# A change to a kernel

A Trainium2 kernel in raw Bass. Each change is traced through the code before it is run; then its result is given, and at the end why.

## The inputs

From the reference program:

~~~python
D_MODEL = 1024
BATCH = 1
SEQ = 256
DEPTH = 2
N_A_LAYERS = DEPTH // 2
N_B_LAYERS = DEPTH - N_A_LAYERS
A_CHUNK = 128
A_GROUPS = 8
A_WIDTH = 2 * D_MODEL
A_GROUP_DIM = A_WIDTH // A_GROUPS
B_HEADS = 16
B_HEAD_DIM = D_MODEL // B_HEADS
B_BLOCK = 256
B_TOPK = 3
B_QCHUNK = 32
N_EXPERTS = 64
TOP_K = 8
N_GROUPS = 8
TOPK_GROUPS = 4
EXPERT_DIM = 256
SHARED_DIM = 256
ROUTED_SCALE = 2.5
MOE_ROW_BLOCK = 128
RMS_EPS = 1e-6
LN_EPS = 1e-5
NEG_INF = -1e30
POOL_GROUPS = 4
POOL_GROUP_DIM = 128
POOL_WIDTH = POOL_GROUPS * POOL_GROUP_DIM
POOL_WINDOWS = (2, 4, 8, 16)
LRU_HEADS = 10
LRU_HEAD_DIM = 128
LRU_WIDTH = LRU_HEADS * LRU_HEAD_DIM
CONV_WIDTH = 4
LRU_C = 8.0
D_FF = 2816
EPS = 1e-6
IN_WIDTH = POOL_WIDTH + 2 * LRU_WIDTH + 2 * D_MODEL
_drawn_inputs = setup_inputs
def setup_inputs(seed=0):
    out = dict(first_inputs(seed))
    for name, value in second_inputs(seed + 1).items():
        if name != "x":
            out[name + "_2"] = value
    return out
def setup_inputs(seed=0):
    import zlib
    import numpy as np
    out = dict(_drawn_inputs(seed))
    spreads = {}
    factors = {'norm_mix': 8.0,
     'norm_ffn': 2.809,
     'a_b_in': 8.0,
     'a_ln_g': 8.0,
     'a_ln_b': 8.0,
     'a_b_s': 8.0,
     'kv_norm': 8.0,
     'kv_ada_b': 8.0,
     'norm_ffn1_2': 4.689,
     'norm_mix_2': 3.841,
     'pool_b_2': 54.765,
     'conv_b_2': 3.251,
     'lru_b_a_2': 48.228,
     'lru_b_x_2': 24.067,
     'norm_ffn2_2': 5.632,
     'final_norm_2': 8.777}
    for name, (base, spread) in spreads.items():
        noise = np.random.default_rng([zlib.crc32(name.encode()), seed]).standard_normal(out[name].shape)
        drawn = base * np.exp(spread * noise) if base else spread * noise
        out[name] = __import__('jax').numpy.asarray(drawn.astype(out[name].dtype))
    for name, factor in factors.items():
        out[name] = (out[name] * factor).astype(out[name].dtype)
    return out
~~~

## The kernel

This version passes the check below. Parts that the changes do not touch are left out, as marked.

~~~python
import math
from contextlib import ExitStack
import concourse.bass as bass
from concourse import mybir
F32 = mybir.dt.float32
F32R = mybir.dt.float32r
U32 = mybir.dt.uint32
I32 = mybir.dt.int32
ALU = mybir.AluOpType
ACT = mybir.ActivationFunctionType
AX = mybir.AxisListType
P = 128
D = 1024
K = D // P
S = 256
# ... lines 16 to 30 left out
OVER = 38
# ... lines 32 to 46 left out
GROUPS_PER_TURN = 4
# ... lines 48 to 71 left out
def moe_units():
    quarters = {"T": 4, "M": 2, "L": 1, "O": 1}
    places = {"T": list(range(TOPS)), "M": list(range(TOPS, TOPS + MIDS)), "L": list(range(TOPS + MIDS, E))}
    over = list(range(OVER))
# ... lines 76 to 80 left out
    for kind in kinds:
        unit, at = [], 0
        for c in kind:
            width = quarters[c] * QUARTER
            if c == "O":
                unit.append(("over", over.pop(0), at, width))
# ... lines 87 to 90 left out
        assert at == P
        units.append(tuple(unit))
    assert not over and not any(places.values())
    return units, order
MOE, PLACE_OF = moe_units()
NP = len(MOE)
BATCHES = NP // 2
OVER_PAIR = {blk[1]: p for p, unit in enumerate(MOE) for blk in unit if blk[0] == "over"}
# ... lines 99 to 104 left out
assert len(GRANULES) % BASE_RING == 0
# ... lines 106 to 119 left out
def m_order(m):
    seq = ["rank", "turnr", "index", "g0_3", "prefix", "turnw", "over", "S0"]
# ... lines 122 to 129 left out
class Books:
    def __init__(self):
        self.n = {}
        self.at = {}
    def book(self, what, key, count=1):
        self.at[what, key] = self.n.get(what, 0)
        self.n[what] = self.at[what, key] + count
    def own(self, bk, key, count=1):
        self.book(bk, key, count)
        self.book("own" + bk, key, count)
    def pair(self, key, count, own=True):
        book = self.own if own else self.book
        book("G", key, (count + 1) // 2)
        book("U", key, count // 2)
    def norm(self, n):
        for bk in "GUBM":
            if n not in GAINED_NORMS:
                self.own(bk, "norm_" + NORMS[n])
            elif bk in "BM":
                self.book(bk, "norm_" + NORMS[n])
    def row(self, key):
        for bk in "MB":
            self.own(bk, "row_" + key)
    def swiglu(self, key, groups):
        self.book("unit", key, 3 * groups)
        self.book("down", key, groups)
# ... lines 156 to 162 stand in the diff
    before = [who for i in sorted(SCALED_BY) if i < n for who in SCALED_BY[i]]
    return sum(by in who for who in before + list(SCALED_BY[n][:t + 1]))
def qkv_bank(f):
    return ("Y", 0) if f == 0 else (pair_bank(f), f // 2 - (f % 2 == 0))
def gate_bank(hd):
    return "UG"[hd % 2]
def book_all():
    b = Books()
    b.norm(0)
    b.book("Y", "ada_first")
    b.book("B", "gm_in1")
    b.own("B", "ws")
    b.own("M", "ws")
    b.book("unit", "gm", GM_UNITS)
    b.book("down", "gm", CHUNK_GROUPS)
    b.book("half", "gm", 3)
# ... lines 179 to 182 left out
    for m in range(2):
        b.norm(1 + 2 * m)
        key = f"moe{m}"
# ... lines 186 to 188 left out
        for f, bk in enumerate("UGB"):
# ... lines 190 to 192 left out
        b.book("G", key + "pairs", NP)
        for p in range(NP):
            if p // 2 + 1 < BATCHES:
                b.own("U", f"{key}g{p // 2 + 1}_{2 * (p % 2) + 1}")
            b.own("U", f"{key}down{p}")
        b.own("B", key + "pairs", NP)
        b.book("half", key, 3)
        if m == 0:
            b.norm(2)
            b.book("half", "at", 3)
            b.book("unit", "at", 16)
            b.book("down", "at", 4)
            for bk, count in (("Y", 1), ("G", 5), ("U", 6)):
                b.book(bk, "qkv", count)
            b.book("M", "ada_at", 2)
            b.book("B", "ada_at")
            for bk, count in (("G", PAIRS), ("U", PAIRS), ("B", PAIRS // 2), ("M", PAIRS // 2)):
                b.own(bk, "heads", count)
            b.row("at")
    for l in range(LAYERS):
        b.norm(5 + 3 * l)
        b.swiglu(f"ffn1_{l}", FF_UNITS)
        b.book("half", f"ffn1_{l}", 3)
        b.norm(6 + 3 * l)
        b.book("unit", f"mix_{l}", IN_UNITS + 8 + POOL_UNITS + LRU_UNITS + 4)
        b.book("down", f"mix_{l}", 2 + 5 + 4)
        b.pair(f"in_{l}", IN_FIRST, own=False)
        b.book("B", f"in1_{l}")
        for bk in "MB":
            b.own(bk, f"pool_{l}")
        b.pair(f"gates_{l}", LH)
        for f in range(IN_FIRST, IN_UNITS):
            b.book(pair_bank(f), f"in_{l}_{f}")
        b.book("Y", f"gl_{l}")
        b.book("half", f"lru_{l}", 3)
        b.book("half", f"mix_{l}", 3)
        for bk in "GUBM":
            b.book(bk, f"gp_{l}")
            b.book(bk, f"yp_{l}")
        for bk in "GUBM":
            b.book("own" + bk, f"turned_{l}")
            b.book(bk, f"turned_{l}", 0)
        b.norm(7 + 3 * l)
        b.swiglu(f"ffn2_{l}", FF_UNITS)
        b.book("half", f"ffn2_{l}", 3)
    return b
def swiglu_order(groups):
    order = [("gate", 0), ("up", 0)]
    for n in range(1, groups):
        order += [("gate", n), ("up", n), ("down", n - 1)]
    return order + [("down", groups - 1)]
# ... lines 244 to 252 left out
def build(nc, A, out):
    b = book_all()
    with ExitStack() as ctx:
        place = {}
        def sb(name, shape, dt=F32):
            t = ctx.enter_context(nc.sbuf_tensor(name, shape, dt))
            place[name] = nc.sbuf_base - 4 * math.prod(shape[1:])
            return t
        def over(name, home, at, shape, dt=F32):
            return nc.alloc_sbuf_tensor_at(name, shape, dt, offset=place[home] + 4 * at)
        def sem(name):
            return ctx.enter_context(nc.semaphore(name))
# ... lines 265 to 272 stand in the diff
        h = sb("h", [P, K, S])
        arena = sb("arena", [P, 16448])
        ident = sb("ident", [P, P])
        ones = sb("ones", [P, P])
        mask = sb("mask", [P, KEYS])
        diag = sb("diag", [P, TT, P])
        swi = sb("swi", [P, 4, S])
        silu, hidden = swi[:, 0:2, :], swi[:, 2:4, :]
# ... lines 281 to 285 left out
        before = sb("before", [P, P])
# ... lines 287 to 295 left out
        gated_select = [diag, over("gated_select1", "turned_rank", 0, [P, TT, P])]
# ... lines 297 to 316 left out
        bank = {
            "Y": ctx.enter_context(nc.psum_tensor("Y", [P, TT, D], F32)),
            "G": ctx.enter_context(nc.psum_tensor("G", [P, 2, S], F32)),
            "U": ctx.enter_context(nc.psum_tensor("U", [P, 2, S], F32)),
            "B": ctx.enter_context(nc.psum_tensor("B", [P, 2, S], F32)),
            "M": ctx.enter_context(nc.psum_tensor("M", [P, 2, S], F32)),
# ... lines 323 to 339 left out
        bv_parts = [over("bv_hi", "arena", 6400, [CHUNK_GROUPS, W], F32R), over("bv_lo", "arena", 6656, [CHUNK_GROUPS, W], F32R)]
        bs = wt[0:CHUNK_GROUPS, 0:P]
        bs_parts = [over("bs_hi", "turned_rank", 0, [CHUNK_GROUPS, P], F32R), over("bs_lo", "turned_rank", P, [CHUNK_GROUPS, P], F32R)]
        unit_row = over("unit_row", "arena", 14336, [CHUNK_GROUPS, CHUNK_GROUPS, P], F32R)
        group_hi = over("group_hi", "arena", 10240, [P, 2, TT, W], F32R)
        group_lo = over("group_lo", "arena", 11264, [P, 2, TT, W], F32R)
        wst_parts = [over("wst_hi", "arena", 13312, [P, CHUNK_GROUPS, P], F32R), over("wst_lo", "h", 0, [P, CHUNK_GROUPS, P], F32R)]
# ... lines 347 to 435 left out
        def turned_chunk(n, k):
            if n not in GAINED_NORMS:
                return bank["GUBM"[k // 2]][:, k % 2, :]
            if k % 4 < 2:
                return bank["BM"[k % 4]][:, k // 4, :]
# ... lines 441 to 452 left out
        unit_done = sem("unit_done")
# ... lines 454 to 463 left out
        rows_ready = sem("rows_ready")
# ... lines 465 to 477 left out
        drained = {n: sem("drained" + n) for n in "YGUBM"}
# ... lines 479 to 506 left out
        xr_round = sem("xr_round")
        xr_ready = sem("xr_ready")
        select_ready = sem("select_ready")
        gated_ready = sem("gated_ready")
        base_in = [sem(f"base_in{i}") for i in range(BASE_RING)]
        over_wide_in = [sem(f"over_wide_in{i}") for i in range(OVER_WIDES)]
        over_down_in = [sem(f"over_down_in{i}") for i in range(2)]
# ... lines 514 to 519 stand in the diff
        h_round = sem("h_round")
        shared_first = sem("shared_first")
        gv_ready = sem("gv_ready")
        bias_round = sem("bias_round")
        bias_ready = sem("bias_ready")
        group_round = sem("group_round")
        group_ready = sem("group_ready")
# ... lines 527 to 546 left out
        def arrival(n, turn=0):
            at = order.index(("unit", n)) if n < GM_UNITS else n + RINGED
            return at % RING, turn * (16 * PER_TURN // RING) + 16 * (at // RING + 1)
        def wait_done(eng, n, turn=0):
            eng.wait_ge(unit_done, turn * PER_TURN + (n + 1))
        def wait_full(eng, bk, key, i=0):
# ... lines 553 to 555 left out
        def wait_drained(eng, bk, key, i=0):
            eng.wait_ge(drained[bk], i + (b.at[bk, key] + 1))
        def wait_pair_drained(eng, key, f):
            wait_drained(eng, pair_bank(f), key, f // 2)
        def wait_free(eng, bk, key, i=0):
            n = i + b.at[bk, key]
            if not (isinstance(n, int) and n == 0):
                eng.wait_ge(drained[bk], n)
# ... lines 564 to 580 left out
        for at, name in ((2, "norm_ffn"), (5, "norm_ffn1_2"), (7, "norm_mix_2"), (9, "norm_ffn2_2")):
# ... lines 582 to 602 left out
        def view_a(unit):
            return unit.rearrange("p (k n) -> p k n", k=K)
# ... lines 605 to 607 left out
        def _(eng):
# ... lines 609 to 626 left out
            def wait_eaten(m, g):
# ... lines 628 to 632 left out
                else:
                    wait_full(eng, "B", f"moe{m}pairs", p)
# ... lines 635 to 655 left out
            def load(src, wide, n=None, turn=0):
# ... lines 657 to 667 left out
                eng.dma_start(view_a(dst) if wide == K else view_b(dst), src).then_inc(landed[slot], 16)
# ... lines 669 to 697 left out
            for m in range(2):
# ... lines 699 to 717 left out
                def load_granule(g):
# ... lines 719 to 722 left out
                    place = PLACE_OF[e]
# ... lines 724 to 781 left out
        def _(eng):
# ... lines 783 to 825 left out
            for m in range(LAYERS):
# ... lines 827 to 836 left out
                def load_over_down(j):
                    if j >= 2:
                        wait_full(eng, "B", f"moe{m}pairs", OVER_PAIR[j - 2])
# ... lines 840 to 855 left out
        def _(eng):
            rounded, squared = [0], [0]
            def next_hi(count=1, turn=0):
                for _ in range(count):
                    n = rounded[0]
                    rounded[0] += 1
                    if n >= b.n["unit"]:
                        continue
                    slot, landing = arrival(n, turn)
                    eng.wait_ge(landed[slot], landing)
                    if n >= SPLIT:
                        eng.wait_ge(unit_done, turn * PER_TURN + (n - SPLIT + 1))
                    eng.activation(part_hi[:, n % SPLIT, :], ring[:, slot, :], ACT.Copy).then_inc(hi_ready, 1)
# ... lines 869 to 899 left out
            def gained_out(n, gain):
                i = GAINED_NORMS.index(n)
                for k in range(K):
# ... lines 903 to 906 left out
                    eng.activation(h_hi[:, k, :], turned_chunk(n, k), ACT.Identity, scale=gain[:, k:k + 1]).then_inc(out_round, 1)
            def chunks_out(n, hi, gain, shift):
                use = 0 if n == 0 else 1
                for k in range(K):
# ... lines 911 to 922 left out
                    eng.activation(hi[:, k, :], h_out[:, k, :], ACT.Copy).then_inc(chunk_round, 1)
            def vec(v):
                return ada[:, v * K:(v + 1) * K]
            def experts(m):
# ... lines 927 to 935 left out
                def y_round_out(p):
                    for half, bk in enumerate("UB"):
                        wait_full(eng, "U", f"{key}down{p}") if half == 0 else wait_full(eng, "B", key + "pairs", p)
# ... lines 939 to 944 left out
                for p in range(NP):
# ... lines 946 to 955 left out
                    if m == 1 and p == ROW_PAIRS[1] + 1:
                        eng.dma_start(final_row, A["final_norm"].partition_broadcast(P)).then_inc(final_in, 16)
                    eng.activation(swi[:, p % 2, :], bank["G"][:, 0, :], ACT.Silu).then_inc(silu_ready, 1)
                    if nb < BATCHES:
                        gather_out(nb, f)
                        gather_out(nb, f + 1, "U")
# ... lines 962 to 980 stand in the diff
                silu_group(key, 1)
                with eng.Fori(0, turns) as i:
                    for g in range(GROUPS_PER_TURN):
                        silu_group(key, 2 + g, i)
                rounded[0] += (turns - 1) * PER_TURN
                for n in range(2 + turns * GROUPS_PER_TURN, groups):
# ... lines 987 to 990 left out
            eng.activation(cact[:], cvec[:], ACT.Silu).then_inc(cact_ready, 1)
# ... lines 992 to 1000 left out
            next_hi()
            eng.wait_ge(coef_ready, 1)
            chunks_out(0, h_hi, coef[:, 0], vec(0))
            next_hi(SPLIT - 1)
# ... lines 1005 to 1011 left out
            for f in range(16):
                bk = "B" if f == 1 else pair_bank(f)
                wait_done(eng, b.at["unit", "gm"] + f)
                if f == 0:
                    for t, half_bk in enumerate("GU"):
                        eng.activation(vtok[:, t, 0:W], bank[half_bk][:, 0, :], ACT.Gelu_apprx_tanh).then_inc(drained[half_bk], 1)
                elif f < 8:
# ... lines 1019 to 1034 left out
                next_hi()
            for g in range(CHUNK_GROUPS - 1):
                if g + 2 < CHUNK_GROUPS:
                    group_out(g + 2)
                next_hi()
            for m in range(2):
                norm_squares(1 + 2 * m)
                eng.wait_ge(coef_ready, 2 + 3 * m)
                for q, bk in enumerate("GU"):
# ... lines 1044 to 1049 left out
                for q, bk in enumerate("GUBM"):
                    wait_drained(eng, bk, "norm_" + NORMS[1 + 2 * m])
                    part = slice(2 * q, 2 * q + 2)
                    eng.activation(h_hi[:, part, :], h_out[:, part, :], ACT.Copy).then_inc(h_round, 1)
                next_hi()
# ... lines 1055 to 1064 left out
                eng.activation(silu, bank["G"][:], ACT.Silu).then_inc(drained["G"], 1)
# ... lines 1066 to 1121 left out
            for l in range(LAYERS):
# ... lines 1123 to 1135 left out
                def projected(f, more=True):
# ... lines 1137 to 1149 left out
                    if more:
                        next_hi()
# ... lines 1152 to 1161 left out
                next_hi()
# ... lines 1163 to 1174 left out
                for q in range(4):
                    wait_done(eng, unit + IN_UNITS + q)
                    next_hi()
                for j, bk in enumerate("GUBM"):
                    eng.activation(quarter(gpool, j), spread(j), ACT.Sigmoid).then_inc(drained[bk], 1)
                for q in range(4):
                    wait_done(eng, unit + IN_UNITS + 4 + q)
                    next_hi()
# ... lines 1183 to 1189 left out
                next_hi(POOL_UNITS + LRU_UNITS + 4 - 1)
# ... lines 1191 to 1194 left out
                next_hi()
# ... lines 1196 to 1198 left out
        def _(eng):
            mm = eng.matmul
# ... lines 1201 to 1203 left out
            def exact(out, w, x, start, stop, **more):
                mm(out, lhsT=w[0], rhs=x[0], start=start, stop=False, **more)
                mm(out, lhsT=w[0], rhs=x[1], start=False, stop=False, **more)
                return mm(out, lhsT=w[1], rhs=x[0], start=False, stop=stop, **more)
            def up_matmuls(parts, bk, stride2, ready=None, h_parts=(h_hi, h_lo), between=None):
                hi, lo = h_parts
                u = [view_a(p) for p in parts]
                for c in range(2):
                    cs = slice(c, None, 2) if stride2 else slice(c * P, (c + 1) * P)
                    for k in range(K):
                        if ready is not None and c == 0:
                            eng.wait_ge(h_ready, ready + k // 2 + 1)
                        last = exact(bank[bk][:, c, :], [v[:, k, cs] for v in u], (hi[:, k, :], lo[:, k, :]),
                                     k == 0, k == K - 1)
# ... lines 1218 to 1223 stand in the diff
                for k in range(K):
                    if k in (4, 5):
                        wait_drained(eng, "BM"[k - 4], "norm_" + norm)
                    else:
                        eng.wait_ge(lo_early, at + (k + 1 if k < 4 else k - 1))
                    for c, bk in enumerate("GU"):
                        cs = slice(c, None, 2) if stride2 else slice(c * P, (c + 1) * P)
                        last = exact(bank[bk][:, 0, :], [v[:, k, cs] for v in u], (h_hi[:, k, :], h_lo[:, k, :]),
                                     k == 0, k == K - 1)
                last.then_inc(unit_done, 1)
            def first_rows_unit(parts, row, bias_parts):
                u = [view_a(p) for p in parts]
                for bk in "GU":
                    for i, v in enumerate(bias_parts):
                        mm(bank[bk][:, 0, :], lhsT=row, rhs=v[:], start=(i == 0), stop=False)
                for k in range(K):
                    eng.wait_ge(chunk_ready, k + 1)
                    for t, bk in enumerate("GU"):
                        ts = slice(t * P, (t + 1) * P)
                        last = exact(bank[bk][:, 0, :], (h_hi[:, k, ts], h_lo[:, k, ts]), [v[:, k, :] for v in u], False, k == K - 1)
                last.then_inc(unit_done, 1)
            def rows_matmuls(parts, bk, bias=None, h_parts=(h_hi, h_lo)):
                hi, lo = h_parts
                u = [view_a(p) for p in parts]
                for t in range(TT):
                    ts = slice(t * P, (t + 1) * P)
                    if bias is not None:
                        row, bias_parts = bias
                        for i, v in enumerate(bias_parts):
                            mm(bank[bk][:, t, :], lhsT=row, rhs=v[:], start=(i == 0), stop=False)
                    for k in range(K):
                        last = exact(bank[bk][:, t, :], (hi[:, k, ts], lo[:, k, ts]), [v[:, k, :] for v in u],
                                     bias is None and k == 0, k == K - 1)
                last.then_inc(unit_done, 1)
            def down_matmuls(parts, rows, first, end, to=None, halves=False, frees=None):
                u = [view_b(p) for p in parts]
                for t in range(TT):
                    ts = slice(t * P, (t + 1) * P)
                    for half in range(2):
# ... lines 1263 to 1266 left out
                        for c in range(2):
                            hi, lo = rows(c)
                            last = exact(o, (hi[:, ts], lo[:, ts]), [v[:, c, hs] for v in u], first and c == 0, end and c == 1)
                        if halves == "each" and (t, half) != (1, 1):
                            last.then_inc(half_done, 1)
                last.then_inc(unit_done, 1)
            def split_rows(n, turn=0):
                eng.wait_ge(rows_ready, turn * GROUPS_PER_TURN + (n + 1))
                return lambda c: (rows_hi[:, n % 2, c, :], rows_lo[:, n % 2, c, :])
            def h_rows(q):
                return lambda c: (h_hi[:, 2 * q + c, :], h_lo[:, 2 * q + c, :])
            def norm_turn(n):
                for t in range(TT):
# ... lines 1280 to 1283 left out
                    for q in range(4):
                        bk = ("BM", "GUBM")[n not in GAINED_NORMS][q:q + 1]
# ... lines 1286 to 1289 left out
                            last = eng.transpose(turned_chunk(n, k)[:, t * P:(t + 1) * P], scaled[:, t, k::K], ident[:])
                        if t == 1:
                            last.then_inc(bank_turned if n in GAINED_NORMS else filled[bk], 1)
            def swiglu(key, groups, ready):
                unit0 = b.at["unit", key]
                def up_first():
# ... lines 1296 to 1308 stand in the diff
                def group(n, turn=0):
                    up_part(n, turn)
                    down_part(n - 1, turn)
                up_first()
                group(1)
                turns = (groups - 2) // GROUPS_PER_TURN
                with eng.Fori(0, turns) as i:
                    for g in range(GROUPS_PER_TURN):
                        group(2 + g, i)
                for n in range(2 + turns * GROUPS_PER_TURN, groups):
                    group(n)
                down_part(groups - 1, end=True)
            def keep_busy(bk, key, count):
                wait_free(eng, bk, key)
                for _ in range(count):
                    mm(bank[bk][:].rearrange("p a s -> p (a s)"), lhsT=y_hi[:, 0:P], rhs=y_hi[:, 0:HALF], start=True, stop=True)
            def experts(m, ready):
                key, pairs = f"moe{m}", f"moe{m}pairs"
                unit0 = b.at["unit", key]
                odd = b.at["down", key] % 2
# ... lines 1329 to 1334 left out
                def landed_wide(p, tile, half):
                    kind, n, _, _ = MOE[p][tile]
                    if kind == "over":
# ... lines 1338 to 1341 left out
                def landed_down(p, tile):
                    kind, n, _, _ = MOE[p][tile]
                    if kind == "over":
# ... lines 1345 to 1347 left out
                def shared_down(rows, parts, n):
                    t, half = n // 2, n % 2
                    ts, hs = slice(t * P, (t + 1) * P), slice(half * HALF, (half + 1) * HALF)
                    u = [view_b(v) for v in parts]
                    for c in range(2):
                        hi, lo = rows(c)
                        last = exact(Y[:, t, hs], (hi[:, ts], lo[:, ts]), [v[:, c, hs] for v in u], c == 0, False)
                    if n == 3:
                        last.then_inc(unit_done, 1)
                def shared_rows(c):
                    if c == 0:
                        eng.wait_ge(shared_first, m + 1)
                    else:
                        eng.wait_ge(rows_ready, b.at["down", key] + 1)
                    return rows_hi[:, odd, c, :], rows_lo[:, odd, c, :]
                def ranks():
# ... lines 1364 to 1366 left out
                    mm(Mf[:, 0, 0:E], lhsT=before[:], rhs=taken[:, 0, :], start=True, stop=True, skip_group_check=True)
                    mm(Mf[:, 0, E:2 * E], lhsT=ones[:], rhs=taken[:, 0, :], start=True, stop=False, skip_group_check=True)
                    mm(Mf[:, 0, E:2 * E], lhsT=before[:], rhs=taken[:, 1, :], start=False, stop=True, skip_group_check=True)
                    for t in range(TT):
                        mm(Mf[0:E, 1, 0:1], lhsT=taken[:, t, :], rhs=ones[:, 0:1], start=(t == 0), stop=(t == 1),
                           skip_group_check=True)
                    for t in range(TT):
                        last = mm(Mf[0:E, 1, E:2 * E], lhsT=ones[:, 0:E], rhs=taken[:, t, :], start=(t == 0), stop=(t == 1),
                                  skip_group_check=True)
# ... lines 1376 to 1402 left out
                def over_tables():
                    eng.wait_ge(pick_ready, m + 1)
                    wait_drained(eng, "M", key + "turnw")
                    wait_free(eng, "M", key + "over")
# ... lines 1407 to 1414 left out
                    mm(Mf_row[:, at:at + OVER], lhsT=expert_row[:], rhs=owner[:, E:], start=True, stop=True,
                       skip_group_check=True).then_inc(filled["M"], 1)
                def first_gather():
# ... lines 1418 to 1420 left out
                    for t in range(TT):
                        eng.wait_ge(xr_ready, TT * m + t + 1)
                        for f, bk in enumerate("UGBM"):
                            for c in range(2):
                                k = 2 * f + c
                                rhs = select[:, (1 + odd) % 2, t, :]
                                mm(bank[bk][:, c, :], lhsT=xr_hi[:, t, k, :], rhs=rhs, start=(t == 0 and c == 0), stop=False,
                                   skip_group_check=True)
                                last = mm(bank[bk][:, c, :], lhsT=xr_lo[:, t, k, :], rhs=rhs, start=False, stop=(t == 1),
                                          skip_group_check=True)
# ... lines 1431 to 1449 left out
                def up(p, ks):
                    if ks[0] == 0:
                        if p:
                            wait_drained(eng, "U" if p > 1 else "M", f"{key}g{p // 2}_3")
                        wait_free(eng, "G", pairs, p)
                    for k in ks:
# ... lines 1456 to 1459 left out
                        for tile, first, width in column_tiles(p):
                            at = (p % 2) * P + first
                            last = mm(bank["G"][first:first + width], lhsT=gathered[p // 2 % 2][:, k, at:at + width],
                                      rhs=units[tile][:, :, k % (K // 2), :], start=(k == 0), stop=(k == K - 1),
                                      skip_group_check=True)
# ... lines 1465 to 1468 left out
                def turn_hidden(p):
                    wait_drained(eng, "G", pairs, p)
# ... lines 1471 to 1474 left out
                def down(p):
                    wait_drained(eng, "M", f"{key}T{p}")
                    u = [landed_down(p, tile) for tile in range(len(MOE[p]))]
                    for half, bk in enumerate("UB"):
                        wait_free(eng, "U", f"{key}down{p}") if half == 0 else wait_free(eng, "B", pairs, p)
                        for c in range(2):
                            for tile, first, width in column_tiles(p):
                                rows = slice(first, first + width)
                                last = mm(bank[bk][rows].rearrange("p a s -> p (a s)"),
                                          lhsT=turned_hidden[:, p % 2, c, rows],
                                          rhs=u[tile][:, c, half * HALF:(half + 1) * HALF], start=(c == 0), stop=(c == 1),
                                          skip_group_check=True)
                        last.then_inc(filled[bk], 1)
                def scatter(p, t, half):
                    wait_drained(eng, "U", f"{key}down{p}") if half == 0 else wait_drained(eng, "B", pairs, p)
# ... lines 1490 to 1497 left out
                def gain_row_half(half):
# ... lines 1499 to 1501 left out
                    mm(Mf[:].rearrange("p a s -> p (a s)"), lhsT=ones[:], rhs=part, start=True, stop=True).then_inc(filled["M"], 1)
# ... lines 1503 to 1517 left out
                for q, bk in enumerate("GU"):
                    parts = wait_unit(unit0 + q)
# ... lines 1520 to 1522 left out
                parts = wait_unit(unit0 + 2)
# ... lines 1524 to 1628 left out
            for n in range(GM_UNITS):
                if n < 16:
                    parts = wait_unit(n)
# ... lines 1632 to 1637 left out
                    if n == 1:
                        wait_free(eng, "B", "gm_in1")
# ... lines 1640 to 1658 left out
            for m in range(2):
# ... lines 1660 to 1688 left out
                def first_queries(parts):
# ... lines 1690 to 1695 left out
                    last.then_inc(unit_done, 1)
                for f in range(12):
                    parts = wait_unit(at0 + f)
# ... lines 1699 to 1728 left out
                def values(pair):
# ... lines 1730 to 1733 left out
                    for t in range(TT):
                        for head in range(2):
                            rows = slice(DH * head, DH * head + DH)
                            at = (2 * pair + head) * DH
                            last = mm(bank[bk][rows, 0, t * P:S], lhsT=va[:, t, at:at + DH],
                                      rhs=pt[:, pair % 2, head, 2 * t * P:(2 + t) * P], start=(t == 0), stop=(t == 1),
                                      skip_group_check=True)
# ... lines 1741 to 1748 left out
                for q in range(4):
                    if q == 3:
                        row_fill("at", gain_diag)
                    down_matmuls(wait_unit(at0 + 12 + q), split_rows(b.at["down", "at"] + q), q == 0, q == 3,
                                 halves="each" if q == 3 else False)
            for l in range(LAYERS):
# ... lines 1755 to 1758 left out
                for f in range(IN_UNITS):
                    parts = wait_unit(unit + f)
# ... lines 1761 to 1765 left out
                    if f == 1:
                        wait_free(eng, "B", f"in1_{l}")
# ... lines 1768 to 1792 left out
                down = b.at["down", f"mix_{l}"]
                for q in range(POOL_UNITS):
                    down_matmuls(wait_unit(unit + 20 + q), split_rows(down + q), q == 0, q == POOL_UNITS - 1, spread,
                                 frees=f"yp_{l}")
                wait_drained(eng, "Y", f"gl_{l}")
                for q in range(LRU_UNITS):
                    down_matmuls(wait_unit(unit + 22 + q), split_rows(down + 2 + q), q == 0, q == LRU_UNITS - 1,
# ... lines 1800 to 1809 left out
                def first_split(c):
                    if c == 0:
                        eng.wait_ge(first_rows, l + 1)
                    else:
                        eng.wait_ge(rows_ready, down + 7 + 1)
                    return rows_hi[:, (down + 7) % 2, c, :], rows_lo[:, (down + 7) % 2, c, :]
                for q in range(4):
                    down_matmuls(wait_unit(unit + 27 + q), split_rows(down + 7 + q) if q else first_split, q == 0, q == 3,
# ... lines 1818 to 1821 left out
        def _(eng):
# ... lines 1823 to 1861 left out
            def split(src, n, read=None, turn=0):
                if read is not None:
                    wait_done(eng, read, turn)
                hi = rows_hi[:, n % 2]
                eng.tensor_copy(hi, src).then_inc(rows_round, 1)
                eng.wait_ge(rows_round, turn * GROUPS_PER_TURN + (n + 1))
                eng.tensor_tensor(rows_lo[:, n % 2], src, hi.bitcast(F32), ALU.subtract).then_inc(rows_ready, 1)
            def split_first(src, n, read):
                wait_done(eng, read)
                hi, lo = rows_hi[:, n % 2], rows_lo[:, n % 2]
                link(eng.tensor_copy(hi[:, 0, :], src[:, 0, :]))
                eng.tensor_tensor(lo[:, 0, :], src[:, 0, :], hi[:, 0, :].bitcast(F32), ALU.subtract).then_inc(first_rows, 1)
                eng.tensor_copy(hi[:, 1, :], src[:, 1, :]).then_inc(rows_round, 1)
                eng.wait_ge(rows_round, n + 1)
                eng.tensor_tensor(lo[:, 1, :], src[:, 1, :], hi[:, 1, :].bitcast(F32), ALU.subtract).then_inc(rows_ready, 1)
            def chunks_rest(n, hi, lo, gain, shift):
                use = 0 if n == 0 else 1
                for first in (0, 4):
# ... lines 1880 to 1884 left out
                    for k in range(first, first + 4):
                        eng.wait_ge(chunk_round, K * use + k + 1)
                        eng.tensor_tensor(lo[:, k, :], h_out[:, k, :], hi[:, k, :].bitcast(F32), ALU.subtract).then_inc(chunk_ready, 1)
            def split_h(src, key, hi=h_hi, lo=h_lo):
                halves = []
                for q, bk in enumerate("GUBM"):
                    part = slice(2 * q, 2 * q + 2)
                    wait_drained(eng, bk, key)
                    halves.append(mark(eng.tensor_copy(hi[:, part, :], src[:, part, :])))
                    lo_h(src, q, halves, hi, lo)
            def lo_h(src, q, halves, hi, lo):
                part = slice(2 * q, 2 * q + 2)
                eng.wait_ge(dve_step, halves[q])
                eng.tensor_tensor(lo[:, part, :], src[:, part, :], hi[:, part, :].bitcast(F32), ALU.subtract)\
# ... lines 1899 to 1909 left out
            def gained_rest(n, gain):
                for k in range(K):
                    eng.wait_ge(out_round, K * GAINED_NORMS.index(n) + k + 1)
                    eng.scalar_tensor_tensor(out=h_lo[:, k, :], in0=turned_chunk(n, k), scalar=gain[:, k:k + 1],
                                             in1=h_hi[:, k, :].bitcast(F32), op0=ALU.mult, op1=ALU.subtract)\
                       .then_inc({4: drained["B"], 5: drained["M"]}.get(k, lo_early), 1)
# ... lines 1916 to 1944 left out
                    if i < 3:
                        eng.wait_ge(half_done, b.at["half", key] + i + 1)
                    else:
                        norm_scale(norm, (0,))
                        wait_done(eng, last_unit)
                    add_half(t, half, gain, row)
# ... lines 1951 to 1967 stand in the diff
                turns = (groups - 2) // GROUPS_PER_TURN
                hidden_group(key, 1)
                with eng.Fori(0, turns) as i:
                    for g in range(GROUPS_PER_TURN):
                        hidden_group(key, 2 + g, i)
                split_off[0] += (turns - 1) * PER_TURN
                for n in range(2 + turns * GROUPS_PER_TURN, groups):
# ... lines 1975 to 1987 left out
            def experts(m):
                key, pairs = f"moe{m}", f"moe{m}pairs"
                odd = b.at["down", key] % 2
# ... lines 1991 to 2008 left out
                def rank_experts():
# ... lines 2010 to 2016 left out
                    link(eng.tensor_reduce(place_of, keys[:, 1, :], AX.X, ALU.add))
# ... lines 2018 to 2020 left out
                    eng.tensor_copy(turned_rank[:], Mf[0:E, 0, :]).then_inc(drained["M"], 1)
# ... lines 2022 to 2028 left out
                def over_blocks():
# ... lines 2030 to 2032 left out
                    eng.tensor_reduce(wanted, need[:, 0:8], AX.X, ALU.add)
                    link(eng.tensor_reduce(given, need[:, 8:12], AX.X, ALU.add))
# ... lines 2035 to 2037 left out
                def tables_out(p):
                    wait_full(eng, "M", f"{key}S{p}")
                    eng.tensor_reduce(slot_gate[:, p % 2:p % 2 + 1], Mf[:, 0, :], AX.X, ALU.max)
# ... lines 2041 to 2051 left out
                    eng.tensor_copy(wt[:], Mf[0:E, 0, :]).then_inc(drained["M"], 1)
                def over_tables_out():
                    wait_full(eng, "M", key + "over")
# ... lines 2055 to 2060 left out
                    wait_drained(eng, "M", key + "over")
                def gated_hidden(p):
                    eng.wait_ge(silu_ready, NP * m + p + 1)
                    wait_drained(eng, "M", f"{key}S{p}")
                    eng.scalar_tensor_tensor(out=swi[:, 2 + p % 2, :], in0=bank["G"][:, 1, :], scalar=slot_gate[:, p % 2:p % 2 + 1],
                                             in1=swi[:, p % 2, :], op0=ALU.mult, op1=ALU.mult).then_inc(drained["G"], 1)
# ... lines 2067 to 2084 left out
                    eng.tensor_copy(late_row, Mf[:].rearrange("p a s -> p (a s)")).then_inc(drained["M"], 1)
# ... lines 2086 to 2091 left out
                wait_drained(eng, "G", key)
                wait_done(eng, b.at["unit", key] + 1)
                eng.wait_ge(rows_ready, b.at["down", key])
                hi, lo = rows_hi[:, odd], rows_lo[:, odd]
                link(eng.tensor_tensor(hidden[:, 0, :], silu[:, 0, :], bank["U"][:, 0, :], ALU.mult))
                link(eng.tensor_copy(hi[:, 0, :], hidden[:, 0, :]))
                eng.tensor_tensor(lo[:, 0, :], hidden[:, 0, :], hi[:, 0, :].bitcast(F32), ALU.subtract).then_inc(shared_first, 1)
# ... lines 2099 to 2103 left out
                eng.tensor_tensor(hidden[:, 1, :], silu[:, 1, :], bank["U"][:, 1, :], ALU.mult).then_inc(drained["U"], 1)
                wait_drained(eng, "U", key)
                eng.tensor_copy(hi[:, 1, :], hidden[:, 1, :]).then_inc(rows_round, 1)
                eng.wait_ge(rows_round, b.at["down", key] + 1)
                eng.tensor_tensor(lo[:, 1, :], hidden[:, 1, :], hi[:, 1, :].bitcast(F32), ALU.subtract).then_inc(rows_ready, 1)
# ... lines 2109 to 2120 left out
                eng.tensor_copy(blocks_to, Mf[0:E, 0, 0:1]).then_inc(drained["M"], 1)
# ... lines 2122 to 2211 left out
            def moments(n):
                wait_pair_drained(eng, "gm_in", 2 * n)
                if n == 0:
                    wait_drained(eng, "B", "gm_in1")
# ... lines 2216 to 2224 left out
            for f, bk in enumerate("BM"):
                wait_full(eng, bk, "ws")
                hi, lo = [w[:, 4 * f:4 * f + 4, :] for w in wst_parts]
# ... lines 2228 to 2277 left out
            for m in range(2):
# ... lines 2279 to 2390 left out
                for q in range(4):
                    wait_drained(eng, "B", "heads", q)
# ... lines 2393 to 2410 left out
            for l in range(LAYERS):
# ... lines 2412 to 2428 left out
                wait_drained(eng, "B", f"in1_{l}")
# ... lines 2430 to 2458 left out
                unit, down = b.at["unit", f"mix_{l}"], b.at["down", f"mix_{l}"]
# ... lines 2460 to 2566 left out
~~~

## The check

Each version is built for the chip and then run in the instruction-level simulator with its race detector on. The run must end, and the outputs must be finite and agree with the reference within bounds. A version can fail by a data race, a semaphore race, a deadlock, NaN or inf, wrong values, a read of memory that it has not written, or a refusal by the build. The simulator fills memory that was never written with NaN and refuses most reads of bytes that still belong to an earlier tile. The race detector takes semaphore waits and drains, with what follows from them, as order. Queue order serves between TensorE's matmuls and transposes, except in the row-tile case below; on another engine it does not order a compute instruction's write after an earlier compute instruction's read, whatever the distance. It also counts as data races, when nothing orders them, two engines on one PSUM bank and 32-partition quadrant, reads included; two matmuls from different row tiles of one tiling mode into one bank and quadrant; and two Pool instructions in which different Q7 cores both read or both write the same 16 partitions, the cores being counted from each operand's start partition. A wait on an engine's compute instruction covers its earlier compute instructions. Most reads of SBUF or PSUM bytes last written under another tensor's name are refused, padding included.

## Change 1, to the kernel above

~~~diff
--- before.py
+++ after.py
@@ -156,7 +156,9 @@
         self.book("G", key, groups)
         self.book("U", key, groups)
         if key.startswith("ffn"):
-            self.book("B", "up0_" + key)
+            self.book("B", key, groups)
+            self.book("M", key, groups - 1)
+            self.book("gated", key, groups - 1)
 def pair_bank(f):
     return "GU"[f % 2]
 def scaled_count(n, t, by):
@@ -265,8 +267,9 @@
         ring = sb("ring", [P, RING, UNIT])
         part_hi = sb("part_hi", [P, SPLIT, UNIT], F32R)
         part_lo = sb("part_lo", [P, SPLIT, UNIT], F32R)
-        h_hi = sb("h_hi", [P, K, S], F32R)
-        h_lo = sb("h_lo", [P, K, S], F32R)
+        h_both = sb("h_both", [P, 2, K, S], F32R)
+        h_hi, h_lo = h_both[:, 0], h_both[:, 1]
+        place["h_hi"], place["h_lo"] = place["h_both"], place["h_both"] + 4 * K * S
         rows_hi = sb("rows_hi", [P, 2, 2, S], F32R)
         rows_lo = sb("rows_lo", [P, 2, 2, S], F32R)
         x = sb("x", [P, TT, D])
@@ -514,6 +517,8 @@
         pair_half = sem("pair_half")
         pair_up = sem("pair_up")
         silu_ready = sem("silu_ready")
+        gate_out = sem("gate_out")
+        hidden_out = sem("hidden_out")
         y_round = sem("y_round")
         scattered = sem("scattered")
         h_ready = sem("h_ready")
@@ -962,19 +967,19 @@
                 root_table()
                 y_round_out(NP - 1)
             def silu_group(key, n, turn=0):
-                wait_done(eng, b.at["unit", key] + max(3 * n - 1, 0), turn)
-                if n == 1:
-                    wait_drained(eng, "B", "up0_" + key)
-                elif n:
-                    eng.wait_ge(drained["U"], turn * GROUPS_PER_TURN + (b.at["U", key] + n))
+                if n:
+                    next_hi(1, turn)
                 if n == 0:
+                    wait_done(eng, b.at["unit", key])
                     for c, bk in enumerate("GU"):
                         eng.activation(silu[:, c, :], bank[bk][:, 0, :], ACT.Silu).then_inc(drained[bk], 1)
                 else:
-                    eng.activation(silu, bank["G"][:], ACT.Silu).then_inc(drained["G"], 1)
+                    wait_drained(eng, "G", key, turn * GROUPS_PER_TURN + n)
+                    wait_drained(eng, "U", key, turn * GROUPS_PER_TURN + n)
+                    eng.activation(silu, silu, ACT.Silu).then_inc(gate_out, 1)
                 if n == FF_UNITS - 1:
                     root_table()
-                next_hi(2 if n == 0 else 3, turn)
+                next_hi(2, turn)
             def swiglu(key, groups):
                 turns = (groups - 2) // GROUPS_PER_TURN
                 silu_group(key, 0)
@@ -1218,6 +1223,14 @@
                     if c == 0 and between is not None:
                         between()
                 last.then_inc(unit_done, 1)
+            def up_both(parts, banks):
+                hi, lo = [view_a(p) for p in parts]
+                for c, bk in enumerate(banks):
+                    for k in range(K):
+                        mm(bank[bk][:], lhsT=hi[:, k, c::2], rhs=h_both[:, :, k, :], start=(k == 0), stop=False, skip_group_check=True)
+                        last = mm(bank[bk][:, 0, :], lhsT=lo[:, k, c::2], rhs=h_hi[:, k, :], start=False, stop=(k == K - 1),
+                                  skip_group_check=True)
+                last.then_inc(unit_done, 1)
             def first_up(parts, stride2, norm):
                 u = [view_a(p) for p in parts]
                 at = 6 * GAINED_NORMS.index(NORMS.index(norm))
@@ -1296,13 +1309,14 @@
                     for bk in "GU":
                         wait_free(eng, bk, key)
                     first_up(wait_unit(unit0), True, ready)
-                    wait_free(eng, "B", "up0_" + key)
+                    wait_free(eng, "B", key)
                     up_matmuls(wait_unit(unit0 + 1), "B", True)
                 def up_part(n, turn=0):
-                    for q, bk in enumerate("GU"):
+                    for q, banks in enumerate(("GU", "BM")):
                         parts = wait_unit(unit0 + 3 * n - 1 + q, turn)
-                        wait_free(eng, bk, key, turn * GROUPS_PER_TURN + n)
-                        up_matmuls(parts, bk, True)
+                        for bk in banks:
+                            wait_free(eng, bk, key, turn * GROUPS_PER_TURN + (n - (bk == "M")))
+                        up_both(parts, banks)
                 def down_part(n, turn=0, end=False):
                     parts = wait_unit(unit0 + 3 * n + 4 - end * 2, turn)
                     down_matmuls(parts, split_rows(b.at["down", key] + n, turn), n == 0, end, halves="each" if end else False)
@@ -1951,17 +1965,28 @@
             def hidden_group(key, n, turn=0):
                 i4 = turn * GROUPS_PER_TURN
                 next_lo(1, turn)
-                wait_drained(eng, "G", key, i4 + n)
                 if n == 0:
+                    wait_drained(eng, "G", key)
                     wait_drained(eng, "U", key)
-                wait_done(eng, b.at["unit", key] + max(3 * n, 1), turn)
-                eng.wait_ge(rows_ready, i4 + (b.at["down", key] + n))
-                bk = "B" if n == 0 else "U"
-                eng.tensor_tensor(hidden, silu, bank[bk][:], ALU.mult).then_inc(drained[bk], 1)
-                if n == 0:
-                    wait_drained(eng, "B", "up0_" + key)
+                    wait_done(eng, b.at["unit", key] + 1)
+                    eng.wait_ge(rows_ready, b.at["down", key])
+                    eng.tensor_tensor(hidden, silu, bank["B"][:], ALU.mult).then_inc(drained["B"], 1)
+                    wait_drained(eng, "B", key)
                 else:
-                    wait_drained(eng, "U", key, i4 + n)
+                    wait_done(eng, b.at["unit", key] + (3 * n - 1), turn)
+                    for c, bk in enumerate("GU"):
+                        o = bank[bk]
+                        eng.tensor_reduce(silu[:, c, :], o[:].rearrange("p a s -> p s a"), AX.X, ALU.add).then_inc(drained[bk], 1)
+                    wait_done(eng, b.at["unit", key] + 3 * n, turn)
+                    eng.wait_ge(rows_ready, i4 + (b.at["down", key] + n))
+                    for c, bk in enumerate("BM"):
+                        o = bank[bk]
+                        eng.tensor_reduce(hidden[:, c, :], o[:].rearrange("p a s -> p s a"), AX.X, ALU.add).then_inc(drained[bk], 1)
+                    wait_drained(eng, "B", key, i4 + n)
+                    wait_drained(eng, "M", key, i4 + (n - 1))
+                    eng.wait_ge(gate_out, i4 + (b.at["gated", key] + n))
+                    eng.tensor_tensor(hidden, hidden, silu, ALU.mult).then_inc(hidden_out, 1)
+                    eng.wait_ge(hidden_out, i4 + (b.at["gated", key] + n))
                 split(hidden, b.at["down", key] + n, None, turn)
                 next_lo(1 if n in (0, FF_UNITS - 1) else 2, turn)
             def swiglu(key, groups):
~~~

### Trace

1. Hunks in order.
 - Books: for ffn keys, "B" gets `groups` bookings (was one `up0_`), "M" gets `groups - 1`, and a "gated" counter gets `groups - 1`.
 - SBUF: `h_hi` and `h_lo` become halves of `h_both`; two `place` entries are set by hand.
 - Semaphores: `gate_out` and `hidden_out` are added.
 - ACT `silu_group`: one `next_hi` moves ahead of the silu, and for n≥1 the silu works in place in SBUF.
 - PE: `up_both` is added; `up_first` waits on "B", key; `up_part` uses banks GU for the gate and BM for the up.
 - DVE `hidden_group`: four reductions from PSUM, then a product, then the split.

2. Layout. `h_both` is 2·8·256·4 = 16384 bytes, the sum of the two 8192-byte tensors. `place["h_lo"]` adds 4·K·S = 8192. The overlays on either home keep their offsets and SBUF does not grow. `h_both[:, 0]` is a [P,K,S] view, so `h_hi[:, k, :]` still resolves. Do the bytes of `h_both[:, :, k, :]` have a writer under that name? ACT `gained_out` writes `h_hi` and DVE `gained_rest` writes `h_lo`, both now views of `h_both`. `first_up` has already waited for all eight k by `lo_early` and drained B and M. The name is closed by those views, the order by those waits.

3. `up_both` operands. `rhs=h_both[:, :, k, :]` is [P,2,256], 512 moving columns; the output `bank[bk][:]` is [P,2,256] fp32, 2048 bytes, one bank. The Trainium skill's PSUM page states that limit as one bank per matmul, and 512 fits. At k=0 the first matmul has start, clearing the bank's bits and overwriting both halves. The second adds lo·h_hi into half 0. For k=1..7 both accumulate. At the end half 0 holds hi·h_hi + lo·h_hi and half 1 holds hi·h_lo: the three products of `exact`. Half 1 never receives stop. Does that matter? The same page says `last_mm` has no observable effect, and both calls carry `skip_group_check`. The values are complete once `unit_done` rises.

4. Mapping of halves. Gate c=0 goes to G and c=1 to U; up c=0 to B and c=1 to M. DVE reduces `"p a s -> p s a"` over a, GU into `silu[:, c, :]` and BM into `hidden[:, c, :]`. This matches the old c index. Output is fp32, and each instruction has one PSUM input, legal on VectorE. The ACT silu has SBUF in and out.

5. Bank counts, with a0 the booking base of each bank. n=0: ACT drains G and U to a0+1, DVE drains B to a0+1. n=1: PE waits G≥a0+1, U≥a0+1, B≥a0+1 and M≥a0+0, as `n - (bk == "M")` is 0. DVE's reductions bring G, U, B to a0+2 and M to a0+1. n=6 (turn 1, g=0): constants are n=2 plus 4, so G≥a0+6 and M≥a0+5, the values after group 5. n=10, after two turns of four: G≥a0+10 and M≥a0+9; the final counts are 11 and 10, equal to the bookings. PE never overwrites a bank before its reduction.

6. Mixed incrementers on G. ACT increments for n=0, DVE for n≥1. Can a wait be met by the wrong one? DVE `hidden_group(0)` waits for both G and U before its later increments. The M increments of `gained_rest` and of the reductions are both DVE's, and PE has waited for the former. The order is fixed.

7. SBUF hazards at group 1. DVE writes `silu` after group 0's product, waited by `wait_drained(eng, "B", key)`, and after ACT's write, waited by G and U. ACT waits G and U at n, rewrites `silu` and raises `gate_out`. DVE waits `gate_out` ≥ at+n, B and M, multiplies into `hidden`, and waits `hidden_out` ≥ at+n before `split`. Group 2's reduction into `silu` comes after that wait, so the product's read and ACT's access are ordered. `hidden` is rewritten after `wait_ge(rows_ready, ...)`, which covers the previous split's reads. Both new counters advance once per group and carry `i4` in the loop.

8. `rows_hi[:, n % 2]` is rewritten at n. The previous reader is down n-2, unit 3(n-2)+4 = 3n-2. DVE waits unit 3n before the split. Closed.

9. Does ACT now waiting on DVE make a cycle? `next_lo(1)` precedes DVE's reductions, so DVE may need a part that ACT rounds after silu n. SPLIT's value is left out; the printed gating is `unit_done` for n-SPLIT. If ACT enters group 0 having rounded through unit0+SPLIT-1, group 0's two roundings need units 0 and 1 done. Group n's first then needs unit 3n-1, the gate, and stands before the silu; the other two need units 3n and 3n+1. DVE takes 2 lows for group 0, then one before and two after, pairing with ACT's new order. So `next_lo(1)` at n=1 needs the hi that `next_hi(1)` makes once unit 2 is done, which does not depend on silu 1.

10. PE side of the same question. At n=1, unit 4 (down 0) needs rows 0, made in group 0. DVE waits for unit 3 before its split; unit 3's low part was prepared no later than the end of group 0 for SPLIT of 3, and group 0's waits are on units 0 and 1. At n=2, unit 7 needs rows 1, which needs `gate_out` 1, which needs units 2 and 3 only. At n=10, units 29, 30, 31 and then 32 follow the same shape; the counts 1+2 on ACT equal the old 3. No cycle appears. The start offsets of `next_hi` and `next_lo` rest on left-out lines.

11. Bank conflicts. While DVE reads G and U, PE may write B, M or Y; while DVE reads B and M, PE may run down into Y or the next gate into G and U, after their drains. ACT no longer touches PSUM for n≥1. No pair shares a bank unordered.

12. Weighing. The riskiest new access is the in-place `silu` shared by DVE and ACT; it is closed by the G and U drained waits, `gate_out` and `hidden_out`. The next is the reordered rounding, closed by `next_hi(1, turn)` standing ahead of the silu. Nothing printed fails; what remains is the left-out value of SPLIT and other users of the banks. The forecast is a pass.

Verdict before the run: it passes the check (chance of passing: 80 in 100).

### Result

The version passed the check. It also gave the right result on a Trainium2 chip.

## Why change 1 passed

A near version read memory that it had not written, or went out of bounds:

~~~text
RuntimeError: Attempt to read data for sbuf tensor h_both_49 (id: 11) accessed memory that's potentially conflicting with
  - h_hi (line 260, 
~~~

From that version to this one:

~~~diff
--- before.py
+++ after.py
@@ -268,8 +268,7 @@
         part_hi = sb("part_hi", [P, SPLIT, UNIT], F32R)
         part_lo = sb("part_lo", [P, SPLIT, UNIT], F32R)
-        h_hi = sb("h_hi", [P, K, S], F32R)
-        h_lo = sb("h_lo", [P, K, S], F32R)
-        assert place["h_lo"] == place["h_hi"] + 4 * K * S
-        h_both = over("h_both", "h_hi", 0, [P, 2, K, S], F32R)
+        h_both = sb("h_both", [P, 2, K, S], F32R)
+        h_hi, h_lo = h_both[:, 0], h_both[:, 1]
+        place["h_hi"], place["h_lo"] = place["h_both"], place["h_both"] + 4 * K * S
         rows_hi = sb("rows_hi", [P, 2, 2, S], F32R)
         rows_lo = sb("rows_lo", [P, 2, 2, S], F32R)
@@ -969,4 +968,6 @@
                 y_round_out(NP - 1)
             def silu_group(key, n, turn=0):
+                if n:
+                    next_hi(1, turn)
                 if n == 0:
                     wait_done(eng, b.at["unit", key])
@@ -979,5 +980,5 @@
                 if n == FF_UNITS - 1:
                     root_table()
-                next_hi(2 if n == 0 else 3, turn)
+                next_hi(2, turn)
             def swiglu(key, groups):
                 turns = (groups - 2) // GROUPS_PER_TURN
~~~

The easiest place to break was the name under which the split rows are read. `up_both` takes `rhs=h_both[:, :, k, :]`, while `gained_out` writes `h_hi[:, k, :]` and `gained_rest` writes `h_lo[:, k, :]`. The check states that most reads of bytes last written under another tensor's name are refused.

The near version had separate `h_hi` and `h_lo` and laid `h_both = over("h_both", "h_hi", 0, ...)` on them. Its addresses were right, yet its message refuses a read of `h_both_49` as conflicting with `h_hi`. Here `h_hi, h_lo = h_both[:, 0], h_both[:, 1]` makes both writers write `h_both` itself, so that fault cannot arise.

The second tight place is ACT's order. DVE's `next_lo(1, turn)` stands before the reductions that drain G and U, and ACT's silu waits for those drains. With `next_hi(1, turn)` ahead of the silu, the part DVE needs does not depend on the silu. With that rounding after the silu, each engine would likely wait on the other (not shown by a run: the near version has that order but stopped at the name fault; the body of `next_lo` is left out). The near message shows only the name fault.

The trace in hindsight. The forecast was right. Step 2 decided it: it asked who writes the bytes of `h_both` and found both writers to be its views. Steps 9 and 10 closed the wait cycle.

Two false details. Step 9: "then one before and two after"; at n = 10, `FF_UNITS - 1`, DVE takes one before and one after. Step 10: "gate_out 1, which needs units 2 and 3 only"; the silu waits only for the G and U drains, which follow unit 2. Unit 3 gates the later B and M reductions. Neither changes the finding.

Steps 9 and 10 rest on the left-out SPLIT and start offsets. The pass settles that no hang occurs and that half 1 without a stop flag gives right values, on the chip too.

To carry over. When one matmul is made to read two buffers as a single operand, check that their writers write through views of that tensor, since matching addresses under another name are refused. Where an engine now waits on another's drain, check that whatever the other needs first is issued ahead of that wait.
